# Transformer block: differential attention, mLSTM, gated feed-forward, per-layer gate, final norm

A Trainium2 kernel in Tile, and a series of changes to it. Each change is traced through the code, then its result is given.

The kernel keeps activations mostly as feature rows by token columns, and most projections are three-matmul products of high and low F32R parts, accumulated in PSUM over two 512-column halves. Each attention head loops over eight 128-row query blocks: scores land in `big` tiles, transposes and value products in `mid` tiles, and each group of four blocks is collected in one `oh` tile whose normalisation, `norm_tail`, runs later from the list `tails`. After head 2, `mlstm_gates` computes the mLSTM gate rows in tiles borrowed from the attention pool; mLSTM heads, merge, feed-forward groups and the gated final stage follow. DMAs are issued from SP, and the work is spread over PE, ACT, DVE and POOL. Tile inserts the semaphores from the reads and writes of each tile, and the `bufs` count of each tag limits how many of its tiles live at once.

## The inputs

The reference program's inputs, by name, type and shape:

~~~text
x: float32 [1, 1024, 1024]
p: float32 [1, 1, 1024, 256]
norm1_g: float32 [1, 1024]
w_in: float32 [1, 1024, 5640]
b_if: float32 [1, 8]
conv_m_w: float32 [1, 4, 1024]
lam_q1: float32 [1, 64]
lam_k1: float32 [1, 64]
lam_q2: float32 [1, 64]
lam_k2: float32 [1, 64]
da_norm_g: float32 [1, 128]
ml_norm_g: float32 [1, 128]
w_ya: float32 [1, 512, 1024]
w_yb: float32 [1, 512, 1024]
w_o: float32 [1, 1024, 1024]
norm2_g: float32 [1, 1024]
w_up: float32 [1, 1024, 5632]
conv_f_w: float32 [1, 3, 2816]
conv_f_b: float32 [1, 2816]
w_down: float32 [1, 2816, 1024]
w_ple: float32 [1, 256, 1024]
w_pg: float32 [1, 1024, 1024]
final_g: float32 [1024]
~~~

## The kernel

This version passes the check below.

~~~python
import math
from contextlib import ExitStack
import numpy as np
import concourse.bass as bass
import concourse.tile as tile
from concourse import mybir
from concourse._compat import with_exitstack
F32 = mybir.dt.float32
F32R = mybir.dt.float32r
AF = mybir.ActivationFunctionType
ALU = mybir.AluOpType
AX = mybir.AxisListType
PSUM = bass.MemoryType.PSUM
DRAM = bass.MemoryType.DRAM
P = 128
D = 1024
S = 1024
HALF = 512
KD = D // P
NTB = S // P
H = 4
CHUNK = 64
PLE = 256
D_FF = 2816
NFF = D_FF // P
PLE_TOK = 384
FF_GROUPS = (6, 6, 5, 5)
EPS = 1e-6
LAM_INIT = 0.8 - 0.6 * math.exp(-0.3 * 0)
NEG = -3.0e38
MASKED = -1.0e30
T_Q, T_K, T_VA, T_QM, T_KM, T_VM, T_OM, T_GA, T_GB = 0, 4, 8, 12, 16, 20, 24, 28, 36
_VEC_COLS = {}
_vec_n = 0
for _name, _w in (
    ("g1", KD), ("g2", KD), ("gf", KD),
    ("cm", 8 * 4), ("cf", NFF * 3), ("cb", NFF),
    ("gda", 1), ("gml", 1), ("bi", 1), ("bf", 1),
):
    _VEC_COLS[_name] = (_vec_n, _vec_n + _w)
    _vec_n += _w
N_VEC = _vec_n
@with_exitstack
def block_kernel(ctx: ExitStack, tc: tile.TileContext, a: dict, out: bass.AP):
    nc = tc.nc
    PE, ACT, DVE, POOL, SP = nc.tensor, nc.scalar, nc.vector, nc.gpsimd, nc.sync
    cst = ctx.enter_context(tc.tile_pool(name="cst", bufs=1))
    wp = ctx.enter_context(tc.tile_pool(name="wp", bufs=3))
    xp = ctx.enter_context(tc.tile_pool(name="xp", bufs=16))
    ps_ctx = ExitStack()
    pools = {}
    def psum_phase(tag, **bufs):
        ps_ctx.close()
        for kind, n in bufs.items():
            pools[kind] = ps_ctx.enter_context(tc.tile_pool(name=f"ps_{kind}_{tag}", bufs=n, space=PSUM))
    psum_phase("a", acc=2, mid=2, big=2)
    drp = ctx.enter_context(tc.tile_pool(name="drp", bufs=1, space=DRAM))
    vec = cst.tile([P, N_VEC], F32, tag="vec", name="vec")
    SP.dma_start(out=vec, in_=a["vecs"])
    ident = cst.tile([P, P], F32, tag="ident", name="ident")
    SP.dma_start(out=ident, in_=a["ident"])
    ones = cst.tile([P, P], F32, tag="ones", name="ones")
    DVE.memset(ones, 1.0)
    mhalf = cst.tile([P, NTB], F32, tag="mhalf", name="mhalf")
    DVE.memset(mhalf, -0.5)
    def v(name, i=0, n=1):
        lo = _VEC_COLS[name][0] + i
        return vec[:, lo:lo + n]
    def acc(name):
        return pools["acc"].tile([P, HALF], F32, tag="acc", name=name)
    def mid(name):
        return pools["mid"].tile([P, HALF], F32, tag="mid", name=name)
    def big(name):
        return pools["big"].tile([P, S], F32, tag="big", name=name)
    def half_slice(half):
        return slice(half * HALF, (half + 1) * HALF)
    def split(hi, lo, src, scale=None, lo_eng=None):
        if scale is None:
            ACT.activation(out=hi, in_=src, func=AF.Copy)
            (lo_eng or DVE).tensor_tensor(out=lo, in0=src, in1=hi.bitcast(F32), op=ALU.subtract)
        else:
            ACT.activation(out=hi, in_=src, func=AF.Copy, scale=scale)
            DVE.scalar_tensor_tensor(
                out=lo, in0=src, scalar=scale, in1=hi.bitcast(F32), op0=ALU.mult, op1=ALU.subtract)
    def load_w(dram, nk, cols=P, lo_eng=None):
        pieces = []
        k0 = 0
        while k0 < nk:
            n = min(4, nk - k0)
            wf = wp.tile([P, 4, P], F32, tag="wf", name="wf")
            wh = wp.tile([P, 4, P], F32R, tag="wh", name="wh")
            wl = wp.tile([P, 4, P], F32R, tag="wl", name="wl")
            SP.dma_start(out=wf[:, :n, :cols], in_=dram[:, k0:k0 + n, :])
            split(wh[:, :n, :cols], wl[:, :n, :cols], wf[:, :n, :cols], lo_eng=lo_eng or POOL)
            for k in range(n):
                pieces.append((wh[:, k, :cols], wl[:, k, :cols]))
            k0 += n
        return pieces
    def gemm_part(w, rhs, c, ps):
        n = len(w)
        for k in range(n):
            wh, wl = w[k]
            xh, xl = rhs[k]
            PE.matmul(ps, wh, xh[:, c], start=(k == 0), stop=False)
            PE.matmul(ps, wh, xl[:, c], start=False, stop=False)
            PE.matmul(ps, wl, xh[:, c], start=False, stop=(k == n - 1))
        return ps
    def gemm(w, rhs, name, evict, wide=False):
        pw = big(name) if wide else None
        for half in range(2):
            c = half_slice(half)
            evict(half, c, gemm_part(w, rhs, c, pw[:, c] if wide else acc(name)))
    def rms_cols(ss, dst, tbs, name):
        pcol = mid(f"pcol_{name}")
        n = len(tbs)
        for i, tb in enumerate(tbs):
            PE.matmul(pcol[:, i:i + 1], ss[:, i * P:(i + 1) * P], ones[:, 0:1], start=True, stop=True)
        ms = cst.tile([P, NTB], F32, tag="rms_ms", name="ms")
        DVE.tensor_scalar(out=ms[:, :n], in0=pcol[:, :n], scalar1=1.0 / D, scalar2=EPS, op0=ALU.mult, op1=ALU.add)
        POOL.tensor_tensor(out=dst[:, tbs[0]:tbs[0] + n], in0=ms[:, :n], in1=mhalf[:, :n], op=ALU.pow)
    def rms_bcast(cols, tbs, dst, name):
        for q in range(0, len(tbs), 4):
            pbc = mid(f"pbc_{name}")
            for i, tb in enumerate(tbs[q:q + 4]):
                dg = cst.tile([P, P], F32, tag="rms_dg", name="dg", bufs=2)
                DVE.tensor_scalar(out=dg, in0=ident, scalar1=cols[:, tb:tb + 1], scalar2=None, op0=ALU.mult)
                PE.matmul(pbc[:, i * P:(i + 1) * P], ones, dg, start=True, stop=True)
            n = len(tbs[q:q + 4])
            ACT.activation(out=dst[:, q * P:(q + n) * P], in_=pbc[:, :n * P], func=AF.Copy)
    def sumsq(ss, src, first, pool, n=S, eng=POOL):
        if first:
            ACT.activation(out=ss, in_=src, func=AF.Square)
        else:
            sq = pool.tile([P, n], F32, tag="sq", name="sq")
            ACT.activation(out=sq, in_=src, func=AF.Square)
            eng.tensor_tensor(out=ss, in0=ss, in1=sq, op=ALU.add)
    ALL_TB = list(range(NTB))
    rstd = cst.tile([P, S], F32, tag="rstd", name="rstd1")
    rcol = cst.tile([P, NTB], F32, tag="rcol", name="rcol")
    first = {t: load_w(a["w_in"][t], KD, lo_eng=DVE) for t in (T_Q, T_K)}
    xg = []
    with tc.tile_pool(name="ld", bufs=3) as ld:
        ss = ld.tile([P, S], F32, tag="ss", name="ss1", bufs=1)
        for k in range(KD):
            xt = ld.tile([P, S], F32, tag="xt", name="xt", bufs=6)
            SP.dma_start(out=xt, in_=a["xT"][k * P:(k + 1) * P, :])
            hi = xp.tile([P, S], F32R, tag="X", name="xh")
            lo = xp.tile([P, S], F32R, tag="X", name="xl")
            DVE.tensor_scalar(out=hi, in0=xt, scalar1=v("g1", k), scalar2=None, op0=ALU.mult)
            DVE.scalar_tensor_tensor(out=lo, in0=xt, scalar=v("g1", k), in1=hi.bitcast(F32),
                                     op0=ALU.mult, op1=ALU.subtract)
            sumsq(ss, xt, k == 0, ld, eng=DVE if k >= KD - 2 else POOL)
            xg.append((hi, lo))
        ahead = {}
        for t in (T_Q, T_K):
            pw = big("ps_k") if t == T_K else None
            ahead[t] = [gemm_part(first[t], xg, half_slice(half), pw[:, half_slice(half)] if pw is not None else acc("ps_q"))
                        for half in range(2)]
        rms_cols(ss, rcol, ALL_TB, "n1")
        rms_bcast(rcol, ALL_TB, rstd, "n1")
    def z_tile(t, name, evict):
        if t in ahead:
            for half, ps in enumerate(ahead.pop(t)):
                evict(half, half_slice(half), ps)
        else:
            gemm(load_w(a["w_in"][t], KD), xg, name, evict, wide=t == T_VA)
    def tok_tile(t, tmp, pool, tag, width, name, bufs):
        tk = pool.tile([P, NTB, width], F32, tag=tag, name=name, bufs=bufs)
        def evict(half, c, ps):
            fm = tmp()
            DVE.tensor_tensor(out=fm[:, c], in0=ps, in1=rstd[:, c], op=ALU.mult)
            pt = mid("pt")
            for i in range(4):
                PE.transpose(pt[:, i * P:(i + 1) * P], fm[:, (half * 4 + i) * P:(half * 4 + i + 1) * P], ident)
            ACT.activation(
                out=tk[:, half * 4:half * 4 + 4, 0:P],
                in_=pt.rearrange("p (a b) -> p a b", a=4), func=AF.Copy)
        z_tile(t, f"ps_{name}", evict)
        return tk
    mg = cst.tile([P, 3, 32], F32, tag="mg", name="mg")
    bc_d = drp.tile([2, 32, P], F32, tag="bc_d", name="bc_d")
    def mlstm_gates(at):
        small = at.tile([P, HALF], F32, tag="sw", name="gsmall", bufs=1)
        wgf = small[:, 0:64].rearrange("p (k g) -> p k g", k=KD)
        SP.dma_start(out=wgf, in_=a["w_g"])
        wg = at.tile([P, S], F32R, tag="qk", name="wg", bufs=NQK)
        POOL.memset(wg.bitcast(F32), 0.0)
        wg = wg.rearrange("p (k c) -> p k c", k=KD)
        split(wg[:, :, 0:8], wg[:, :, 8:16], wgf)
        g16 = at.tile([16, S], F32, tag="raw", name="g16", bufs=2)
        for half in range(2):
            c = half_slice(half)
            pgt = acc("pg")
            for k in range(KD):
                PE.matmul(pgt, wg[:, k, :], xg[k][0][:, c], start=(k == 0), stop=False)
                PE.matmul(pgt, wg[:, k, :], xg[k][1][:, c], start=False, stop=(k == KD - 1))
            ACT.activation(out=g16[:, c], in_=pgt[0:16, :], func=AF.Copy)
        pg = mid("pgT")
        for tb in range(NTB):
            PE.transpose(pg[:, tb * 16:(tb + 1) * 16], g16[:, tb * P:(tb + 1) * P], ident[0:16, 0:16])
        gl = small[:, 64:128].rearrange("p (t g) -> p t g", t=NTB)
        gc = small[:, 128:192].rearrange("p (g t) -> p g t", g=8)
        pgv = pg[:, :NTB * 16].rearrange("p (t g) -> p t g", t=NTB)
        ACT.activation(out=gl, in_=pgv[:, :, 8:16], func=AF.Copy)
        DVE.tensor_tensor(out=gl, in0=pgv[:, :, 0:8], in1=gl, op=ALU.add)
        DVE.tensor_tensor(
            out=gc, in0=gl.rearrange("p t g -> p g t"),
            in1=rcol.unsqueeze(1).to_broadcast([P, 8, NTB]), op=ALU.mult)
        rows_t = at.tile([32, S], F32, tag="raw", name="rows", bufs=2)
        rows = [rows_t[:, i * P:(i + 1) * P] for i in range(6)]
        gcf = small[:, 128:192]
        pr = mid("pr")
        PE.transpose(pr[0:32, 0:P], gcf[:, 0:32], ident)
        PE.transpose(pr[0:32, P:2 * P], gcf[:, 32:64], ident)
        ig, fx = rows[0], rows[1]
        DVE.tensor_scalar(out=ig, in0=pr[0:32, 0:P], scalar1=v("bi")[0:32], scalar2=None, op0=ALU.add)
        DVE.tensor_scalar(out=fx, in0=pr[0:32, P:2 * P], scalar1=v("bf")[0:32], scalar2=None, op0=ALU.add)
        y, z, z2, pz = rows[2:6]
        DVE.scalar_tensor_tensor(out=y, in0=fx, scalar=-1.0, in1=fx, op0=ALU.mult, op1=ALU.max)
        ACT.activation(out=y, in_=y, func=AF.Exp, scale=-1.0)
        DVE.tensor_scalar(out=z, in0=y, scalar1=2.0, scalar2=None, op0=ALU.add)
        DVE.reciprocal(out=z, in_=z)
        DVE.tensor_tensor(out=z, in0=z, in1=y, op=ALU.mult)
        DVE.tensor_tensor(out=z2, in0=z, in1=z, op=ALU.mult)
        DVE.tensor_scalar(out=pz, in0=z2, scalar1=1.0 / 15.0, scalar2=None, op0=ALU.mult)
        for d in (13, 11, 9, 7, 5, 3):
            DVE.scalar_tensor_tensor(out=pz, in0=pz, scalar=1.0 / d, in1=z2, op0=ALU.add, op1=ALU.mult)
        DVE.scalar_tensor_tensor(out=pz, in0=pz, scalar=1.0, in1=z, op0=ALU.add, op1=ALU.mult)
        DVE.tensor_scalar(out=fx, in0=fx, scalar1=0.0, scalar2=None, op0=ALU.min)
        DVE.scalar_tensor_tensor(out=fx, in0=pz, scalar=-2.0, in1=fx, op0=ALU.mult, op1=ALU.add)
        b, u, ml = rows[2], rows[0], rows[3]
        DVE.tensor_tensor_scan(out=b, data0=ones[0:32, :], data1=fx, initial=0.0, op0=ALU.mult, op1=ALU.add)
        DVE.tensor_tensor(out=u, in0=ig, in1=b, op=ALU.subtract)
        DVE.tensor_tensor_scan(out=ml, data0=u, data1=u, initial=NEG, op0=ALU.max, op1=ALU.max)
        pl = mid("pl")
        PE.transpose(pl[0:1, 0:32], ml[:, P - 1:P], ident[0:32, 0:32])
        PE.transpose(pl[0:1, 32:64], b[:, P - 1:P], ident[0:32, 0:32])
        el = small[0:1, 192:256]
        DVE.tensor_copy(out=el, in_=pl[0:1, 0:64])
        mp = rows_t[0:1, 6 * P:6 * P + 32]
        DVE.memset(mp, 0.0)
        for h in range(H):
            DVE.tensor_tensor_scan(
                out=mp[:, h * 8 + 1:h * 8 + 8], data0=el[:, h * 8:h * 8 + 7],
                data1=el[:, 32 + h * 8:32 + h * 8 + 7], initial=0.0, op0=ALU.max, op1=ALU.add)
        pc = mid("pc")
        PE.matmul(pc[0:32, 0:1], mp, ones[0:1, 0:1], start=True, stop=True)
        mpc = at.tile([32, 1], F32, tag="cc", name="mpc", bufs=3)
        DVE.tensor_copy(out=mpc, in_=pc[0:32, 0:1])
        nm_, bm, wi, em, wk = rows[4], rows[5], rows[1], rows[5], rows[2]
        DVE.tensor_scalar(out=nm_, in0=ml, scalar1=mpc, scalar2=-1.0, op0=ALU.max, op1=ALU.mult)
        DVE.tensor_tensor(out=bm, in0=b, in1=nm_, op=ALU.subtract)
        ACT.activation(out=wi, in_=nm_, func=AF.Exp, bias=mpc)
        ACT.activation(out=em, in_=bm, func=AF.Exp, scale=-1.0)
        ACT.activation(out=wk, in_=u, func=AF.Exp, bias=nm_[:, P - 1:P])
        SP.dma_start(out=bc_d[0], in_=nm_)
        SP.dma_start(out=bc_d[1], in_=wi)
        pt = mid("pt")
        for i, r in enumerate((u, wk, em)):
            PE.transpose(pt[:, i * 32:(i + 1) * 32], r, ident[0:32, 0:32])
        ACT.activation(out=mg.rearrange("p a b -> p (a b)"), in_=pt[:, 0:96], func=AF.Copy)
    vmp_ctx = ExitStack()
    vmp = vmp_ctx.enter_context(tc.tile_pool(name="vmp", bufs=4, side="right"))
    aop_ctx = ExitStack()
    aop = aop_ctx.enter_context(tc.tile_pool(name="aop", bufs=5, side="right"))
    NQK = 9
    aos = []
    with tc.tile_pool(name="att", bufs=1) as at:
        sc_ = at.tile([P, 256], F32, tag="raw", name="lamv", bufs=2)
        SP.dma_start(out=sc_, in_=a["lam"].partition_broadcast(P))
        tab_c = at.tile([P, S], F32, tag="tabc", name="tab_c")
        tab_s = at.tile([P, S], F32, tag="tabs", name="tab_s")
        SP.dma_start(out=tab_c, in_=a["rope_c"])
        SP.dma_start(out=tab_s, in_=a["rope_s"])
        lp = at.tile([P, 2, 64], F32, tag="oh", name="lp", bufs=2)
        lr = at.tile([P, 2], F32, tag="lr", name="lr")
        lv = sc_.rearrange("p (m two d) -> p m two d", m=2, two=2)
        DVE.tensor_tensor(out=lp, in0=lv[:, :, 0, :], in1=lv[:, :, 1, :], op=ALU.mult)
        DVE.tensor_reduce(out=lr, in_=lp, axis=AX.X, op=ALU.add)
        ACT.activation(out=lr, in_=lr, func=AF.Exp)
        neglam = at.tile([P, 1], F32, tag="neglam", name="neglam")
        DVE.tensor_tensor(out=neglam, in0=lr[:, 1:2], in1=lr[:, 0:1], op=ALU.subtract)
        DVE.tensor_scalar(out=neglam, in0=neglam, scalar1=-LAM_INIT, scalar2=None, op0=ALU.add)
        def raw_tile(name="raw"):
            return at.tile([P, S], F32, tag="raw", name=name, bufs=2)
        UP, DN = slice(0, 64), slice(64, 128)
        def qk_tile(name):
            return at.tile([P, S], F32R, tag="qk", name=name, bufs=NQK)
        def rope_evict(scale, split_parts):
            raw = raw_tile()
            def evict(half, c, ps):
                sw = at.tile([P, HALF], F32, tag="sw", name="sw", bufs=1)
                r = raw[:, c]
                DVE.scalar_tensor_tensor(out=r, in0=ps, scalar=scale, in1=rstd[:, c], op0=ALU.mult, op1=ALU.mult)
                for g in range(4):
                    o = g ^ 1
                    SP.dma_start(out=sw[g * 32:(g + 1) * 32, :], in_=raw[o * 32:(o + 1) * 32, c])
                POOL.tensor_tensor(out=r, in0=r, in1=tab_c[:, c], op=ALU.mult)
                DVE.tensor_tensor(out=sw, in0=sw, in1=tab_s[:, c], op=ALU.mult)
                DVE.tensor_tensor(out=r, in0=r, in1=sw, op=ALU.add)
                split_parts(raw, c)
            return evict
        def sub(out, in0, in1, eng=DVE):
            eng.tensor_tensor(out=out, in0=in0, in1=in1.bitcast(F32), op=ALU.subtract)
        def make_q(h):
            q0, q1 = qk_tile("q0"), qk_tile("q1")
            def parts(rt, c):
                ACT.activation(out=q0[UP, c], in_=rt[UP, c], func=AF.Copy)
                ACT.activation(out=q1[DN, c], in_=rt[DN, c], func=AF.Copy)
                sub(q0[DN, c], rt[UP, c], q0[UP, c])
                sub(q1[UP, c], rt[DN, c], q1[DN, c])
            z_tile(T_Q + h, "ps_q", rope_evict(0.125, parts))
            return q0, q1
        def make_k(h):
            k0, k1, kl = qk_tile("k0"), qk_tile("k1"), qk_tile("kl")
            def parts(rt, c):
                ACT.activation(out=k0[UP, c], in_=rt[UP, c], func=AF.Copy)
                ACT.activation(out=k1[DN, c], in_=rt[DN, c], func=AF.Copy)
                DVE.tensor_copy(out=k0[DN, c], in_=k0[UP, c].bitcast(F32))
                DVE.tensor_copy(out=k1[UP, c], in_=k1[DN, c].bitcast(F32))
                sub(kl[UP, c], rt[UP, c], k0[UP, c], POOL)
                sub(kl[DN, c], rt[DN, c], k1[DN, c])
            z_tile(T_K + h, "ps_k", rope_evict(1.0, parts))
            return (k0, k1), kl
        def make_va(h):
            return tok_tile(T_VA + h, raw_tile, aop, "va", P, "va", 5)
        def norm_tail(aoh, oh, s2, half):
            DVE.tensor_scalar(out=s2, in0=s2, scalar1=1.0 / P, scalar2=EPS, op0=ALU.mult, op1=ALU.add)
            POOL.tensor_tensor(out=s2, in0=s2, in1=mhalf[:, 0:4], op=ALU.pow)
            DVE.tensor_scalar(out=s2, in0=s2, scalar1=1.0 - LAM_INIT, scalar2=None, op0=ALU.mult)
            POOL.tensor_tensor(out=oh, in0=oh, in1=s2.unsqueeze(2).to_broadcast([P, 4, P]), op=ALU.mult)
            po = mid("po")
            for i in range(4):
                PE.transpose(po[:, i * P:(i + 1) * P], oh[:, i, :], ident)
            ACT.activation(out=aoh[:, half_slice(half)], in_=po, func=AF.Copy, scale=v("gda"))
        tails = []
        def attend(h, qs, ks, kl, va):
            aoh = aop.tile([P, S], F32, tag="va", name="aoh")
            for qb in range(NTB):
                nk = (qb + 1) * P
                qc = slice(qb * P, (qb + 1) * P)
                rs = at.tile([P, 2], F32, tag="rsum", name="rsum", bufs=3)
                nm = at.tile([P, 2], F32, tag="nmax", name="nmax", bufs=3)
                def scores(o, m, n0, n1):
                    r = (UP, DN)[m]
                    PE.matmul(o, qs[m][:, qc], ks[m][:, n0:n1], start=True, stop=False)
                    PE.matmul(o, qs[m][r, qc], kl[r, n0:n1], start=False, stop=True)
                def expo(m, e, s_):
                    ACT.activation(out=e, in_=s_, func=AF.Exp, bias=nm[:, m:m + 1], scale=1.0,
                                   accum_out=rs[:, m:m + 1])
                if nk <= HALF:
                    ps = big("ps_s").rearrange("p (m k) -> p m k", m=2)
                    for m in range(2):
                        scores(ps[:, m, 0:nk], m, 0, nk)
                    DVE.memset(ps[0:CHUNK, :, nk - CHUNK:nk], NEG)
                    DVE.tensor_reduce(out=nm, in_=ps[:, :, :nk], axis=AX.X, op=ALU.max, negate=True)
                    et = at.tile([P, S], F32, tag="e", name="e", bufs=4)
                    es = [et[:, 0:nk], et[:, HALF:HALF + nk]]
                    for m in range(2):
                        expo(m, es[m], ps[:, m, :nk])
                else:
                    es = []
                    for m in range(2):
                        ps = big("ps_s")
                        for n0 in range(0, nk, HALF):
                            n1 = min(nk, n0 + HALF)
                            scores(ps[:, n0:n1], m, n0, n1)
                        DVE.memset(ps[0:CHUNK, nk - CHUNK:nk], NEG)
                        DVE.tensor_reduce(out=nm[:, m:m + 1], in_=ps[:, :nk], axis=AX.X, op=ALU.max, negate=True)
                        et = at.tile([P, S], F32, tag="e", name="e", bufs=4)
                        expo(m, et[:, :nk], ps[:, :nk])
                        es.append(et[:, :nk])
                rr = at.tile([P, 2], F32, tag="rr", name="rr", bufs=3)
                DVE.reciprocal(out=rr, in_=rs)
                cc = at.tile([P, 1], F32, tag="cc", name="cc", bufs=3)
                DVE.scalar_tensor_tensor(out=cc, in0=rs[:, 0:1], scalar=neglam, in1=rr[:, 1:2],
                                         op0=ALU.mult, op1=ALU.mult)
                DVE.scalar_tensor_tensor(out=es[0], in0=es[1], scalar=cc, in1=es[0], op0=ALU.mult, op1=ALU.add)
                wT = at.tile([P, S], F32, tag="wT", name="wT", bufs=2)
                for j0 in range(0, qb + 1, 4):
                    j1 = min(qb + 1, j0 + 4)
                    pt = mid("pt")
                    for j in range(j0, j1):
                        PE.transpose(pt[:, (j - j0) * P:(j - j0 + 1) * P], es[0][:, j * P:(j + 1) * P], ident)
                    ACT.activation(out=wT[:, j0 * P:j1 * P], in_=pt[:, :(j1 - j0) * P], func=AF.Copy)
                pav = mid("pav")
                for j in range(qb + 1):
                    PE.matmul(pav[:, :P], wT[:, j * P:(j + 1) * P], va[:, j, :], start=(j == 0), stop=(j == qb))
                i = qb % 4
                if i == 0:
                    oh = at.tile([P, 4, P], F32, tag="oh", name="oh", bufs=2)
                    s2 = at.tile([P, 4], F32, tag="s2", name="s2", bufs=2)
                DVE.tensor_scalar(out=oh[:, i, :], in0=pav[:, :P], scalar1=rr[:, 0:1], scalar2=None, op0=ALU.mult)
                ACT.activation(out=es[0][:, 0:P], in_=oh[:, i, :], func=AF.Square, accum_out=s2[:, i:i + 1])
                if i == 3:
                    tails.append((aoh, oh, s2, qb // 4))
                if tails and (i == 1 or (qb == NTB - 1 and h == H - 1)):
                    norm_tail(*tails.pop())
            aos.append(aoh)
        qk = [(make_q(0), *make_k(0))]
        vas = [make_va(0)]
        for h in range(H):
            if h + 1 < H:
                qk.append((make_q(h + 1), *make_k(h + 1)))
            attend(h, *qk[h], vas[h])
            if h + 1 < H:
                vas.append(make_va(h + 1))
            if h == 2:
                mlstm_gates(at)
        v1s = []
        for h in range(H):
            v1 = tok_tile(T_VM + h, raw_tile, vmp, "vm", P + 1, "v1", 4)
            DVE.memset(v1[:, :, P:P + 1], 1.0)
            v1s.append(v1)
    yp_ctx = ExitStack()
    yp = yp_ctx.enter_context(tc.tile_pool(name="yp", bufs=16))
    ao_hl = []
    for h in range(H):
        hi = yp.tile([P, S], F32R, tag="y", name="aoh")
        lo = yp.tile([P, S], F32R, tag="y", name="aol")
        split(hi, lo, aos[h])
        ao_hl.append((hi, lo))
    aop_ctx.close()
    hm_hl = []
    ya = []
    with tc.tile_pool(name="mw", bufs=4) as mw:
        mask = mw.tile([P, P], F32, tag="mask", name="mask", bufs=1)
        SP.dma_start(out=mask, in_=a["mask"])
        def work(name, w=S):
            return mw.tile([P, w], F32, tag="m", name=name)
        def half_tile(name):
            return mw.tile([P, HALF], F32, tag="sg", name=name, bufs=2)
        def conv_silu(t, name, scale):
            cv = mw.tile([P, S], F32, tag="cv", name="cv", bufs=3)
            i = t - T_QM
            prev = []
            def evict(half, c, ps):
                zr = mw.tile([P, 3 + HALF], F32, tag="zr", name="zr", bufs=2)
                DVE.tensor_tensor(out=zr[:, 3:], in0=ps, in1=rstd[:, c], op=ALU.mult)
                if half:
                    DVE.tensor_copy(out=zr[:, 0:3], in_=prev[0][:, HALF:HALF + 3])
                prev.append(zr)
                o = cv[:, c]
                DVE.tensor_scalar(out=o, in0=zr[:, 3:], scalar1=v("cm", i * 4 + 3), scalar2=None, op0=ALU.mult)
                for j in (2, 1, 0):
                    d = 0 if half else 3 - j
                    DVE.scalar_tensor_tensor(out=o[:, d:], in0=zr[:, j + d:j + HALF], scalar=v("cm", i * 4 + j),
                                             in1=o[:, d:], op0=ALU.mult, op1=ALU.add)
                sg = half_tile("sg")
                ACT.activation(out=sg, in_=o, func=AF.Sigmoid)
                if scale is None:
                    POOL.tensor_tensor(out=o, in0=o, in1=sg, op=ALU.mult)
                else:
                    DVE.scalar_tensor_tensor(out=o, in0=o, scalar=scale, in1=sg, op0=ALU.mult, op1=ALU.mult)
            z_tile(t, f"ps_{name}", evict)
            return cv
        def gate_sigmoid(t, name, then, tile_of):
            def evict(half, c, ps):
                g = tile_of(c)
                DVE.tensor_tensor(out=g, in0=ps, in1=rstd[:, c], op=ALU.mult)
                ACT.activation(out=g, in_=g, func=AF.Sigmoid)
                then(half, c, g)
            z_tile(t, f"ps_{name}", evict)
        def mlstm_head(h):
            v1 = v1s[h]
            qT, kT = qks[h]
            g = slice(h * 8, h * 8 + 8)
            wb = work("wb")
            SP.dma_start(out=wb, in_=bc_d[1, g, :].rearrange("c t -> (c t)").partition_broadcast(P))
            dec = mw.tile([P, NTB], F32, tag="dec", name="dec", bufs=2)
            DVE.tensor_copy(out=dec, in_=wb.rearrange("p (c t) -> p c t", c=NTB)[:, :, P - 1])
            POOL.tensor_tensor(out=wb, in0=wb, in1=qT, op=ALU.mult)
            xb = work("xb")
            SP.dma_start(out=xb, in_=bc_d[0, g, :].rearrange("c t -> (c t)").partition_broadcast(P))
            xv = xb.rearrange("p (c t) -> p c t", c=NTB)
            POOL.tensor_tensor(out=xv, in0=xv, in1=mask.unsqueeze(1).to_broadcast([P, NTB, P]), op=ALU.add)
            for c in range(NTB):
                ACT.activation(out=xv[:, c, :], in_=xv[:, c, :], func=AF.Exp, bias=mg[:, 0, h * 8 + c:h * 8 + c + 1])
            kw = work("kw")
            pS = big("pS")
            pk = big("pk")
            for c in range(NTB):
                cs = slice(c * P, (c + 1) * P)
                PE.matmul(pS[:, cs], kT[:, cs], qT[:, cs], start=True, stop=True)
                PE.transpose(pk[:, cs], kT[:, cs], ident)
            DVE.tensor_tensor(out=xb, in0=pS, in1=xb, op=ALU.mult)
            DVE.tensor_tensor(
                out=kw.rearrange("p (c d) -> p c d", c=NTB), in0=pk.rearrange("p (c d) -> p c d", c=NTB),
                in1=mg[:, 1, g].unsqueeze(2).to_broadcast([P, NTB, P]), op=ALU.mult)
            num = work("num", NTB * (P + 1)).rearrange("p (c e) -> p c e", c=NTB)
            C = None
            for c in range(NTB):
                cs = slice(c * P, (c + 1) * P)
                pn = mid("pn")
                PE.matmul(pn[:, :P + 1], xb[:, cs], v1[:, c, :], start=True, stop=(c == 0))
                if c:
                    PE.matmul(pn[:, :P + 1], wb[:, cs], C, start=False, stop=True)
                ACT.activation(out=num[:, c, :], in_=pn[:, :P + 1], func=AF.Copy)
                if c < NTB - 1:
                    pc = mid("pc")
                    PE.matmul(pc[:, :P + 1], kw[:, cs], v1[:, c, :], start=True, stop=True)
                    Cn = mw.tile([P, P + 1], F32, tag="C", name="C", bufs=2)
                    if c == 0:
                        DVE.tensor_copy(out=Cn, in_=pc[:, :P + 1])
                    else:
                        DVE.scalar_tensor_tensor(out=Cn, in0=C, scalar=dec[:, c:c + 1], in1=pc[:, :P + 1],
                                                 op0=ALU.mult, op1=ALU.add)
                    C = Cn
            def col(name):
                return mw.tile([P, NTB], F32, tag=name, name=name, bufs=2)
            rd, mu, var = col("rd"), col("mu"), col("var")
            DVE.scalar_tensor_tensor(out=rd, in0=num[:, :, P], scalar=-1.0, in1=num[:, :, P], op0=ALU.mult, op1=ALU.max)
            DVE.tensor_tensor(out=rd, in0=rd, in1=mg[:, 2, g], op=ALU.max)
            DVE.reciprocal(out=rd, in_=rd)
            DVE.tensor_reduce(out=mu, in_=num[:, :, 0:P], axis=AX.X, op=ALU.add)
            DVE.tensor_scalar(out=mu, in0=mu, scalar1=-1.0 / P, scalar2=None, op0=ALU.mult)
            DVE.tensor_tensor(out=num[:, :, 0:P], in0=num[:, :, 0:P],
                              in1=mu.unsqueeze(2).to_broadcast([P, NTB, P]), op=ALU.add)
            POOL.tensor_tensor(out=num[:, :, 0:P], in0=num[:, :, 0:P],
                               in1=rd.unsqueeze(2).to_broadcast([P, NTB, P]), op=ALU.mult)
            for c in range(NTB):
                ACT.activation(out=xb[:, c * P:(c + 1) * P], in_=num[:, c, 0:P], func=AF.Square, accum_out=var[:, c:c + 1])
            DVE.tensor_scalar(out=var, in0=var, scalar1=1.0 / P, scalar2=EPS, op0=ALU.mult, op1=ALU.add)
            POOL.tensor_tensor(out=var, in0=var, in1=mhalf, op=ALU.pow)
            POOL.tensor_tensor(out=num[:, :, 0:P], in0=num[:, :, 0:P],
                               in1=var.unsqueeze(2).to_broadcast([P, NTB, P]), op=ALU.mult)
            return num
        def mlstm_out(h, num):
            om = vmp.tile([P, NTB, P + 1], F32, tag="vm", name="om").rearrange("p a b -> p (a b)")
            hi = yp.tile([P, S], F32R, tag="y", name="hmh")
            lo = yp.tile([P, S], F32R, tag="y", name="hml")
            def finish(half, c, om):
                pt = mid("pt")
                for i in range(4):
                    PE.transpose(pt[:, i * P:(i + 1) * P], num[:, half * 4 + i, 0:P], ident)
                DVE.scalar_tensor_tensor(out=om, in0=pt, scalar=v("gml"), in1=om, op0=ALU.mult, op1=ALU.mult)
                split(hi[:, c], lo[:, c], om)
            gate_sigmoid(T_OM + h, "om", finish, lambda c: om[:, c])
            hm_hl.append((hi, lo))
        def y_a(j):
            t = yp.tile([P, S], F32, tag="y", name="ya")
            gemm(load_w(a["w_ya"][j], 4), ao_hl, "ps_ya",
                 lambda half, c, ps: ACT.activation(out=t[:, c], in_=ps, func=AF.Copy))
            ya.append(t)
        def make_qk(h):
            return conv_silu(T_QM + h, "qm", None), conv_silu(T_KM + h, "km", P ** -0.5)
        qks = [make_qk(0)]
        for j in range(KD):
            y_a(j)
        for h in range(H):
            num = mlstm_head(h)
            for j in (2 * h, 2 * h + 1):
                gate_sigmoid(
                    T_GA + j, "ga",
                    lambda half, c, g: POOL.tensor_tensor(out=ya[j][:, c], in0=ya[j][:, c], in1=g, op=ALU.mult),
                    lambda c: half_tile("sga"))
            mlstm_out(h, num)
            if h + 1 < H:
                qks.append(make_qk(h + 1))
    vmp_ctx.close()
    merged = []
    with tc.tile_pool(name="cp", bufs=8) as cp:
        sgb = []
        for j in range(KD):
            t = cp.tile([P, S], F32, tag="sgb", name="sgb")
            gate_sigmoid(T_GB + j, "gb", lambda half, c, g: None, lambda c: t[:, c])
            sgb.append(t)
        psum_phase("c", acc=6, mid=2)
        for j in range(KD):
            hi = xp.tile([P, S], F32R, tag="X", name="mh")
            lo = xp.tile([P, S], F32R, tag="X", name="ml")
            def evict(half, c, ps):
                DVE.tensor_tensor(out=sgb[j][:, c], in0=ps, in1=sgb[j][:, c], op=ALU.mult)
                DVE.tensor_tensor(out=ya[j][:, c], in0=sgb[j][:, c], in1=ya[j][:, c], op=ALU.add)
                split(hi[:, c], lo[:, c], ya[j][:, c])
            gemm(load_w(a["w_yb"][j], 4), hm_hl, "ps_yb", evict)
            merged.append((hi, lo))
    yp_ctx.close()
    xr = ctx.enter_context(tc.tile_pool(name="xr", bufs=8))
    hp = ctx.enter_context(tc.tile_pool(name="hp", bufs=16))
    x1, h2 = [], []
    with tc.tile_pool(name="n2", bufs=2) as n2:
        ss = n2.tile([P, S], F32, tag="ss", name="ss2", bufs=1)
        for j in range(KD):
            t = xr.tile([P, S], F32, tag="x1", name="x1")
            SP.dma_start(out=t, in_=a["xT"][j * P:(j + 1) * P, :])
            hi = hp.tile([P, S], F32R, tag="h", name="h2h")
            lo = hp.tile([P, S], F32R, tag="h", name="h2l")
            def evict(half, c, ps):
                DVE.tensor_tensor(out=t[:, c], in0=ps, in1=t[:, c], op=ALU.add)
                split(hi[:, c], lo[:, c], t[:, c], scale=v("g2", j))
                sumsq(ss[:, c], t[:, c], j == 0, n2, HALF)
            gemm(load_w(a["w_o"][j], KD), merged, "ps_o", evict)
            x1.append(t)
            h2.append((hi, lo))
        rms_cols(ss, rcol, ALL_TB, "n2")
        rms_bcast(rcol, ALL_TB, rstd, "n2")
    with tc.tile_pool(name="ff", bufs=2) as ff:
        f0 = 0
        for gn in FF_GROUPS:
            gated = []
            for t in range(f0, f0 + gn):
                ac = ff.tile([P, S], F32, tag="ac", name="ac")
                prev = []
                def evict_a(half, c, ps):
                    ar = ff.tile([P, 2 + HALF], F32, tag="ar", name="ar")
                    DVE.tensor_tensor(out=ar[:, 2:], in0=ps, in1=rstd[:, c], op=ALU.mult)
                    if half:
                        DVE.tensor_copy(out=ar[:, 0:2], in_=prev[0][:, HALF:HALF + 2])
                    prev.append(ar)
                    o = ac[:, c]
                    DVE.tensor_scalar(out=o, in0=ar[:, 2:], scalar1=v("cf", t * 3 + 2), scalar2=v("cb", t),
                                      op0=ALU.mult, op1=ALU.add)
                    for j in (1, 0):
                        d = 0 if half else 2 - j
                        DVE.scalar_tensor_tensor(out=o[:, d:], in0=ar[:, j + d:j + HALF], scalar=v("cf", t * 3 + j),
                                                 in1=o[:, d:], op0=ALU.mult, op1=ALU.add)
                    ACT.activation(out=o, in_=o, func=AF.Gelu_apprx_tanh)
                    POOL.tensor_tensor(out=o, in0=o, in1=rstd[:, c], op=ALU.mult)
                gemm(load_w(a["w_up"][t], KD), h2, "ps_a", evict_a)
                hi = xp.tile([P, S], F32R, tag="X", name="gh")
                lo = xp.tile([P, S], F32R, tag="X", name="gl")
                def evict_g(half, c, ps):
                    DVE.tensor_tensor(out=ac[:, c], in0=ps, in1=ac[:, c], op=ALU.mult)
                    split(hi[:, c], lo[:, c], ac[:, c])
                gemm(load_w(a["w_up"][NFF + t], KD), h2, "ps_g", evict_g)
                gated.append((hi, lo))
            for j in range(KD):
                gemm(load_w(a["w_down"][j][:, f0:f0 + gn, :], gn), gated, "ps_d",
                     lambda half, c, ps: DVE.tensor_tensor(out=x1[j][:, c], in0=ps, in1=x1[j][:, c], op=ALU.add))
            f0 += gn
    with tc.tile_pool(name="fin", bufs=2) as fp:
        ph = []
        for k in range(PLE // P):
            hi = fp.tile([P, S], F32R, tag="ph", name="ph")
            lo = fp.tile([P, S], F32R, tag="pl", name="pl")
            for half in range(2):
                c = half_slice(half)
                t = wp.tile([P, HALF], F32, tag="wf", name="pf")
                SP.dma_start(out=t, in_=a["pT"][k * P:(k + 1) * P, c])
                split(hi[:, c], lo[:, c], t)
            ph.append((hi, lo))
        def load_wpg(j):
            hi = xp.tile([P, KD, P], F32R, tag="X", name="wpgh")
            lo = xp.tile([P, KD, P], F32R, tag="X", name="wpgl")
            for k in range(0, KD, 4):
                wf = wp.tile([P, 4, P], F32, tag="wf", name="wf")
                SP.dma_start(out=wf, in_=a["w_pg"][j][:, k:k + 4, :])
                split(hi[:, k:k + 4, :], lo[:, k:k + 4, :], wf)
            return [(hi[:, k, :], lo[:, k, :]) for k in range(KD)]
        wpg = []
        x2 = []
        for j in range(KD):
            hi = hp.tile([P, S], F32R, tag="h", name="x2h")
            lo = hp.tile([P, S], F32R, tag="h", name="x2l")
            for half in range(2):
                c = half_slice(half)
                split(hi[:, c], lo[:, c], x1[j][:, c])
            x2.append((hi, lo))
        def final_norm(ss, t0, t1):
            n = t1 - t0
            tbs = list(range(t0 // P, t1 // P))
            rms_cols(ss, rcol, tbs, "n3")
            rb = fp.tile([P, PLE_TOK], F32, tag="sg", name="rb")
            rms_bcast(rcol, tbs, rb, "n3")
            for j in range(KD):
                o = x1[j][:, t0:t1]
                DVE.scalar_tensor_tensor(out=o, in0=o, scalar=v("gf", j), in1=rb[:, :n], op0=ALU.mult, op1=ALU.mult)
                SP.dma_start(out=out[j * P:(j + 1) * P, t0:t1], in_=o)
        pending = None
        for t0, t1 in ((0, 384), (384, 768), (768, 1024)):
            n = t1 - t0
            c = slice(t0, t1)
            ss = fp.tile([P, PLE_TOK], F32, tag="ss", name="ss3")
            for j in range(KD):
                wple = load_w(a["w_ple"][j], PLE // P, lo_eng=DVE)
                if t0 == 0:
                    wpg.append(load_wpg(j))
                pg = gemm_part(wpg[j], x2, c, acc("ps_pg")[:, :n])
                sg = fp.tile([P, PLE_TOK], F32, tag="sg", name="sgp")[:, :n]
                ACT.activation(out=sg, in_=pg, func=AF.Sigmoid)
                pp = gemm_part(wple, ph, c, acc("ps_p")[:, :n])
                DVE.tensor_tensor(out=sg, in0=pp, in1=sg, op=ALU.mult)
                DVE.tensor_tensor(out=x1[j][:, c], in0=x1[j][:, c], in1=sg, op=ALU.add)
                if j == 0:
                    ACT.activation(out=ss[:, :n], in_=x1[j][:, c], func=AF.Square)
                else:
                    ACT.activation(out=sg, in_=x1[j][:, c], func=AF.Square)
                    DVE.tensor_tensor(out=ss[:, :n], in0=ss[:, :n], in1=sg, op=ALU.add)
                if j == 3 and pending:
                    final_norm(*pending)
            pending = (ss, t0, t1)
        final_norm(*pending)
    ps_ctx.close()
def _tiles(w, order=None):
    k, n = w.shape
    return np.ascontiguousarray(w.reshape(k // P, P, n // P, P).transpose(2, 1, 0, 3))
def _cols(vv):
    return np.ascontiguousarray(vv.reshape(-1, P).T)
def _layout(inp):
    f = {k: np.asarray(x) for k, x in inp.items()}
    w_in = f["w_in"][0]
    e = -np.arange(0, 64, 2, dtype=np.float32) / np.float32(64)
    inv = (10000.0 ** e.astype(np.float64)).astype(np.float32)
    ang = (np.arange(S, dtype=np.float32)[:, None] * inv[None, :]).astype(np.float64)
    cos, sin = np.cos(ang).astype(np.float32).T, np.sin(ang).astype(np.float32).T
    w_main = np.concatenate([w_in[:, :3584], w_in[:, 3592:]], axis=1)
    vecs = np.zeros((P, N_VEC), np.float32)
    def put(name, arr):
        lo, hi = _VEC_COLS[name]
        vecs[:arr.shape[0], lo:hi] = arr
    put("g1", _cols(f["norm1_g"][0]))
    put("g2", _cols(f["norm2_g"][0]))
    put("gf", _cols(f["final_g"]))
    put("cm", f["conv_m_w"][0].reshape(4, 8, P).transpose(2, 1, 0).reshape(P, 32))
    put("cf", f["conv_f_w"][0].reshape(3, NFF, P).transpose(2, 1, 0).reshape(P, NFF * 3))
    put("cb", _cols(f["conv_f_b"][0]))
    put("gda", f["da_norm_g"][0].reshape(P, 1))
    put("gml", f["ml_norm_g"][0].reshape(P, 1))
    put("bi", np.repeat(f["b_if"][0, :4], 8).reshape(32, 1))
    put("bf", np.repeat(f["b_if"][0, 4:], 8).reshape(32, 1))
    s_ = np.arange(P)
    return {
        "vecs": vecs,
        "ident": np.eye(P, dtype=np.float32),
        "mask": np.where(s_[:, None] <= s_[None, :], 0.0, MASKED).astype(np.float32),
        "rope_c": np.ascontiguousarray(np.tile(cos, (4, 1))),
        "rope_s": np.ascontiguousarray(np.tile(np.concatenate([-sin, sin], 0), (2, 1))),
        "lam": np.concatenate([f[n][0] for n in ("lam_q1", "lam_k1", "lam_q2", "lam_k2")]),
        "xT": np.ascontiguousarray(f["x"][0].T),
        "pT": np.ascontiguousarray(f["p"][0, 0].T),
        "w_in": _tiles(w_main),
        "w_g": np.ascontiguousarray(w_in[:, 3584:3592].reshape(KD, P, 8).transpose(1, 0, 2)),
        "w_ya": _tiles(f["w_ya"][0]),
        "w_yb": _tiles(f["w_yb"][0]),
        "w_o": _tiles(f["w_o"][0]),
        "w_up": _tiles(f["w_up"][0]),
        "w_down": _tiles(f["w_down"][0]),
        "w_ple": _tiles(f["w_ple"][0]),
        "w_pg": _tiles(f["w_pg"][0]),
    }
def kernel(**inputs):
    import concourse.bacc as _bacc
    from concourse.bass_utils import run_bass_kernel_spmd as _run
    nc = _bacc.Bacc("TRN2", target_bir_lowering=False, num_devices=1)
    arrays = _layout(inputs)
    aps = {
        k: nc.dram_tensor(k, x.shape, mybir.dt.from_np(x.dtype), kind="ExternalInput").ap()
        for k, x in arrays.items()
    }
    out = nc.dram_tensor("out_0_dram", (D, S), F32, kind="ExternalOutput").ap()
    with tile.TileContext(nc) as tc:
        block_kernel(tc, aps, out)
    r = _run(nc, [arrays], core_ids=[0])
    return np.ascontiguousarray(r.results[0]["out_0_dram"].T)[None]
~~~

## The check

Each version is built for the chip and then run in the instruction-level simulator with its race detector on. The run must end, and the outputs must be finite and agree with the reference within bounds. A version can fail by a data race (a PSUM bank conflict among them), a semaphore race, a deadlock, NaN or inf, wrong values, a read of memory that it has not written, or a refusal by the build. The simulator fills memory that was never written with NaN and refuses most reads of bytes that still belong to an earlier tile. Tile gives a tile its slot at its first write; tiles of one tag take their slots in the order in which the code first writes them, while other ready work may be reordered; a deadlock over slots is found when the kernel is built.

## Change 1, to the kernel above

~~~diff
--- before.py
+++ after.py
@@ -198,8 +198,8 @@
         pg = mid("pgT")
         for tb in range(NTB):
             PE.transpose(pg[:, tb * 16:(tb + 1) * 16], g16[:, tb * P:(tb + 1) * P], ident[0:16, 0:16])
-        gl = small[:, 64:128].rearrange("p (t g) -> p t g", t=NTB)
-        gc = small[:, 128:192].rearrange("p (g t) -> p g t", g=8)
+        gl = at.tile([P, NTB, 8], F32, tag="oh", name="gl", bufs=2)
+        gc = at.tile([P, 8, NTB], F32, tag="oh", name="gc", bufs=2)
         pgv = pg[:, :NTB * 16].rearrange("p (t g) -> p t g", t=NTB)
         ACT.activation(out=gl, in_=pgv[:, :, 8:16], func=AF.Copy)
         DVE.tensor_tensor(out=gl, in0=pgv[:, :, 0:8], in1=gl, op=ALU.add)
~~~

The change gives `gl` and `gc` in `mlstm_gates` their own tiles under tag `oh`, where they were column ranges of `small`. Two things are to be checked: whether `gl` and `gc` can each get one of the two `oh` slots given the attention tiles live at that call, and whether the bytes that `gcf` reads are those the multiply into `gc` writes.

`attend` writes one `oh` from `qb` 0 and another from `qb` 4, and `norm_tail` is called at `i == 1`. The second `oh` of head 2 is therefore popped at `qb` 1 of head 3, while `mlstm_gates(at)` is called before head 3. That `oh` keeps one of two slots. `gl` takes the other and holds it until the multiply by `rcol` reads it, and that multiply is the first write of `gc`.

The pending `oh` is last read by the transposes into `po`, a `mid` tile. Tag `mid` has two slots, and head 3's `pav` of `qb` 0 and `qb` 1 are first written before `po`. Both wait for the `DVE.tensor_scalar` into head 3's `oh`, which comes after `gc` in tag `oh`. So `gc` waits for `po`, `po` for a `pav`, and `pav` for an `oh` behind `gc`.

`gcf = small[:, 128:192]` is unchanged, so it reads columns that the multiply no longer writes. This second fault needs a run; slots are settled while building, so the circle is met first.

Verdict: it deadlocks.

Result: the version deadlocked.

~~~text
DeadlockException: Deadlock detected!
Tile gc_2293 (needed by I-2296, InstTensorTensor from kernel.py::206) is waiting for a slot of tag 'oh' of pool 'att' (bufs=2); all of that tag's slots are held by gl_2292, oh_2006.
Tile rr_2453 (needed by I-2454, InstReciprocal from kernel.py::374) is waiting for a slot of tag 'rr' (without tag= or offset=, a tile's tag is its name) of pool 'att' (bufs=3); all of that tag's slots are held by rr_2360, rr_2387, rr_2424.
Tile e_2481 (needed by I-2482, InstActivation from kernel.py::349) is waiting for a slot of tag 'e' (without tag= or offset=, a tile's tag is its name) of pool 'att' (bufs=4); all of that tag's slots are held by e_2357, e_2384, e_2421, e_2450.
[cut]
~~~

## Change 2, to the kernel above

~~~diff
--- before.py
+++ after.py
@@ -127,13 +127,13 @@
                 PE.matmul(pbc[:, i * P:(i + 1) * P], ones, dg, start=True, stop=True)
             n = len(tbs[q:q + 4])
             ACT.activation(out=dst[:, q * P:(q + n) * P], in_=pbc[:, :n * P], func=AF.Copy)
-    def sumsq(ss, src, first, pool, n=S, eng=POOL):
+    def sumsq(ss, src, first, pool, n=S):
         if first:
             ACT.activation(out=ss, in_=src, func=AF.Square)
         else:
             sq = pool.tile([P, n], F32, tag="sq", name="sq")
             ACT.activation(out=sq, in_=src, func=AF.Square)
-            eng.tensor_tensor(out=ss, in0=ss, in1=sq, op=ALU.add)
+            POOL.tensor_tensor(out=ss, in0=ss, in1=sq, op=ALU.add)
     ALL_TB = list(range(NTB))
     rstd = cst.tile([P, S], F32, tag="rstd", name="rstd1")
     rcol = cst.tile([P, NTB], F32, tag="rcol", name="rcol")
@@ -149,21 +149,13 @@
             DVE.tensor_scalar(out=hi, in0=xt, scalar1=v("g1", k), scalar2=None, op0=ALU.mult)
             DVE.scalar_tensor_tensor(out=lo, in0=xt, scalar=v("g1", k), in1=hi.bitcast(F32),
                                      op0=ALU.mult, op1=ALU.subtract)
-            sumsq(ss, xt, k == 0, ld, eng=DVE if k >= KD - 2 else POOL)
+            sumsq(ss, xt, k == 0, ld)
             xg.append((hi, lo))
-        ahead = {}
-        for t in (T_Q, T_K):
-            pw = big("ps_k") if t == T_K else None
-            ahead[t] = [gemm_part(first[t], xg, half_slice(half), pw[:, half_slice(half)] if pw is not None else acc("ps_q"))
-                        for half in range(2)]
         rms_cols(ss, rcol, ALL_TB, "n1")
         rms_bcast(rcol, ALL_TB, rstd, "n1")
     def z_tile(t, name, evict):
-        if t in ahead:
-            for half, ps in enumerate(ahead.pop(t)):
-                evict(half, half_slice(half), ps)
-        else:
-            gemm(load_w(a["w_in"][t], KD), xg, name, evict, wide=t == T_VA)
+        w = first.pop(t, None) or load_w(a["w_in"][t], KD)
+        gemm(w, xg, name, evict, wide=t in (T_K, T_VA))
     def tok_tile(t, tmp, pool, tag, width, name, bufs):
         tk = pool.tile([P, NTB, width], F32, tag=tag, name=name, bufs=bufs)
         def evict(half, c, ps):
@@ -180,8 +172,7 @@
     mg = cst.tile([P, 3, 32], F32, tag="mg", name="mg")
     bc_d = drp.tile([2, 32, P], F32, tag="bc_d", name="bc_d")
     def mlstm_gates(at):
-        small = at.tile([P, HALF], F32, tag="sw", name="gsmall", bufs=1)
-        wgf = small[:, 0:64].rearrange("p (k g) -> p k g", k=KD)
+        wgf = at.tile([P, KD, 8], F32, tag="oh", name="wgf", bufs=2)
         SP.dma_start(out=wgf, in_=a["w_g"])
         wg = at.tile([P, S], F32R, tag="qk", name="wg", bufs=NQK)
         POOL.memset(wg.bitcast(F32), 0.0)
@@ -198,8 +189,8 @@
         pg = mid("pgT")
         for tb in range(NTB):
             PE.transpose(pg[:, tb * 16:(tb + 1) * 16], g16[:, tb * P:(tb + 1) * P], ident[0:16, 0:16])
-        gl = small[:, 64:128].rearrange("p (t g) -> p t g", t=NTB)
-        gc = small[:, 128:192].rearrange("p (g t) -> p g t", g=8)
+        gl = at.tile([P, NTB, 8], F32, tag="oh", name="gl", bufs=2)
+        gc = at.tile([P, 8, NTB], F32, tag="oh", name="gc", bufs=2)
         pgv = pg[:, :NTB * 16].rearrange("p (t g) -> p t g", t=NTB)
         ACT.activation(out=gl, in_=pgv[:, :, 8:16], func=AF.Copy)
         DVE.tensor_tensor(out=gl, in0=pgv[:, :, 0:8], in1=gl, op=ALU.add)
@@ -208,7 +199,7 @@
             in1=rcol.unsqueeze(1).to_broadcast([P, 8, NTB]), op=ALU.mult)
         rows_t = at.tile([32, S], F32, tag="raw", name="rows", bufs=2)
         rows = [rows_t[:, i * P:(i + 1) * P] for i in range(6)]
-        gcf = small[:, 128:192]
+        gcf = gc.rearrange("p g t -> p (g t)")
         pr = mid("pr")
         PE.transpose(pr[0:32, 0:P], gcf[:, 0:32], ident)
         PE.transpose(pr[0:32, P:2 * P], gcf[:, 32:64], ident)
@@ -235,7 +226,7 @@
         pl = mid("pl")
         PE.transpose(pl[0:1, 0:32], ml[:, P - 1:P], ident[0:32, 0:32])
         PE.transpose(pl[0:1, 32:64], b[:, P - 1:P], ident[0:32, 0:32])
-        el = small[0:1, 192:256]
+        el = at.tile([1, 64], F32, tag="sw", name="el", bufs=1)
         DVE.tensor_copy(out=el, in_=pl[0:1, 0:64])
         mp = rows_t[0:1, 6 * P:6 * P + 32]
         DVE.memset(mp, 0.0)
@@ -576,6 +567,9 @@
             gemm(load_w(a["w_yb"][j], 4), hm_hl, "ps_yb", evict)
             merged.append((hi, lo))
     yp_ctx.close()
+    if "dbg" in a:
+        for h in range(KD):
+            SP.dma_start(out=a["dbg"][h], in_=ya[h])
     xr = ctx.enter_context(tc.tile_pool(name="xr", bufs=8))
     hp = ctx.enter_context(tc.tile_pool(name="hp", bufs=16))
     x1, h2 = [], []
@@ -640,15 +634,15 @@
                 SP.dma_start(out=t, in_=a["pT"][k * P:(k + 1) * P, c])
                 split(hi[:, c], lo[:, c], t)
             ph.append((hi, lo))
-        def load_wpg(j):
+        wpg = []
+        for j in range(KD):
             hi = xp.tile([P, KD, P], F32R, tag="X", name="wpgh")
             lo = xp.tile([P, KD, P], F32R, tag="X", name="wpgl")
             for k in range(0, KD, 4):
                 wf = wp.tile([P, 4, P], F32, tag="wf", name="wf")
                 SP.dma_start(out=wf, in_=a["w_pg"][j][:, k:k + 4, :])
                 split(hi[:, k:k + 4, :], lo[:, k:k + 4, :], wf)
-            return [(hi[:, k, :], lo[:, k, :]) for k in range(KD)]
-        wpg = []
+            wpg.append([(hi[:, k, :], lo[:, k, :]) for k in range(KD)])
         x2 = []
         for j in range(KD):
             hi = hp.tile([P, S], F32R, tag="h", name="x2h")
@@ -674,8 +668,6 @@
             ss = fp.tile([P, PLE_TOK], F32, tag="ss", name="ss3")
             for j in range(KD):
                 wple = load_w(a["w_ple"][j], PLE // P, lo_eng=DVE)
-                if t0 == 0:
-                    wpg.append(load_wpg(j))
                 pg = gemm_part(wpg[j], x2, c, acc("ps_pg")[:, :n])
                 sg = fp.tile([P, PLE_TOK], F32, tag="sg", name="sgp")[:, :n]
                 ACT.activation(out=sg, in_=pg, func=AF.Sigmoid)
~~~

The change drops the early T_Q and T_K matmuls, gives `wgf`, `gl`, `gc` and `el` their own tiles, loads all `wpg` weights up front and adds an optional `dbg` output. Two things are to be checked: whether the sixteen `X` tiles of the `wpg` loop all get slots, and whether the two `oh` slots serve `wgf`, `gl`, `gc` and every attention tile then live.

Tag `X` of `xp` has 16 slots, and the `wpg` loop writes 8 `wpgh` and 8 `wpgl` tiles. The `X` tiles before them are the `gated` pairs, whose readers, the `w_down` matmuls, all stand earlier in the code. Each new tile is filled by `split` from a `wf` tile and waits for no later line, so all 16 get slots.

At the call of `mlstm_gates(at)`, `tails` holds the second `oh` of head 2, which `norm_tail` reads only at `qb` 1 of head 3. It keeps one of two `oh` slots. `wgf` takes the other and frees it after `split`; then `gl` takes it. `gl` is last read by the multiply whose output is `gc`, so both slots are held when `gc` needs one.

The pending `oh` is freed by the transposes into `po`, of tag `mid`. In that tag `pr` is first written before `po`, and `pr` transposes `gcf`, now `gc.rearrange("p g t -> p (g t)")`. Thus `gc` waits for `oh`, `oh` for `po`, `po` for `pr`, and `pr` for `gc`.

Verdict: it deadlocks.

Result: the version deadlocked.

~~~text
DeadlockException: Deadlock detected!
Tile gc_2293 (needed by I-2296, InstTensorTensor from kernel.py::197) is waiting for a slot of tag 'oh' of pool 'att' (bufs=2); all of that tag's slots are held by gl_2292, oh_2006.
Tile rsum_2442 (needed by I-2452, InstActivation from kernel.py::340) is waiting for a slot of tag 'rsum' (without tag= or offset=, a tile's tag is its name) of pool 'att' (bufs=3); all of that tag's slots are held by rsum_2349, rsum_2376, rsum_2413.
Tile ps_s_2484 (needed by I-2485, InstMatmult from kernel.py::337) is waiting for a slot of tag 'big' of pool 'ps_big_a' (bufs=2); all of that tag's slots are held by ps_s_2444, ps_s_2475.
Tile ps_v1_2772 (needed by I-2773, InstMatmult from kernel.py::104) is waiting for a slot of tag 'acc' of pool 'ps_acc_a' (bufs=2); all of that tag's slots are held by ps_v1_2692, ps_v1_2725.
[cut]
~~~

## Change 3, to the kernel above

~~~diff
--- before.py
+++ after.py
@@ -149,21 +149,13 @@
             DVE.tensor_scalar(out=hi, in0=xt, scalar1=v("g1", k), scalar2=None, op0=ALU.mult)
             DVE.scalar_tensor_tensor(out=lo, in0=xt, scalar=v("g1", k), in1=hi.bitcast(F32),
                                      op0=ALU.mult, op1=ALU.subtract)
-            sumsq(ss, xt, k == 0, ld, eng=DVE if k >= KD - 2 else POOL)
+            sumsq(ss, xt, k == 0, ld)
             xg.append((hi, lo))
-        ahead = {}
-        for t in (T_Q, T_K):
-            pw = big("ps_k") if t == T_K else None
-            ahead[t] = [gemm_part(first[t], xg, half_slice(half), pw[:, half_slice(half)] if pw is not None else acc("ps_q"))
-                        for half in range(2)]
         rms_cols(ss, rcol, ALL_TB, "n1")
         rms_bcast(rcol, ALL_TB, rstd, "n1")
     def z_tile(t, name, evict):
-        if t in ahead:
-            for half, ps in enumerate(ahead.pop(t)):
-                evict(half, half_slice(half), ps)
-        else:
-            gemm(load_w(a["w_in"][t], KD), xg, name, evict, wide=t == T_VA)
+        w = first.pop(t, None) or load_w(a["w_in"][t], KD)
+        gemm(w, xg, name, evict, wide=t in (T_K, T_VA))
     def tok_tile(t, tmp, pool, tag, width, name, bufs):
         tk = pool.tile([P, NTB, width], F32, tag=tag, name=name, bufs=bufs)
         def evict(half, c, ps):
~~~

The change removes the `ahead` matmuls, so `z_tile` runs T_Q and T_K from the weights kept in `first`, and the `ld` loop's sums all go to POOL. Two things are to be checked: whether the four weight pieces in `first` can pass through the three `wh` and `wl` slots, and whether `ps_k`, now allocated in `z_tile`, gets its `big` slot.

`load_w` with `nk` equal to 8 makes two pieces, so `first` holds four `wh` and four `wl` tiles against three slots each. The fourth pair waits for the first pair, T_Q's rows `k` 0 to 3. Those are read by `gemm` inside `make_q(0)`, which needs the two T_Q pieces, `xg` and two `acc` tiles, one per half, against two slots. `xg` comes from `xt` and `vec` on DVE, independent of the fourth pair, and ready work may pass a write that waits. After `k` 3 of the second half the first pair is free, and T_K's second piece is written.

`wide=t in (T_K, T_VA)` holds for `t` 4 and 8, which are head 0 only. `ps_k` is thus the first tile of tag `big`, with two slots empty, and head 0's value tile takes the other. Each is 4 KiB, two banks; a half is 512 fp32, one bank, so the second half's `start` clears only its own bank. The evictions read `rstd`, written earlier by `rms_bcast`, and wait for no score tile, so their reads free the slot for which a later score tile waits.

Verdict: it passes the check.

Result: the version passed the check.

## Change 4, to the kernel above

~~~diff
--- before.py
+++ after.py
@@ -324,16 +324,6 @@
             return (k0, k1), kl
         def make_va(h):
             return tok_tile(T_VA + h, raw_tile, aop, "va", P, "va", 5)
-        def norm_tail(aoh, oh, s2, half):
-            DVE.tensor_scalar(out=s2, in0=s2, scalar1=1.0 / P, scalar2=EPS, op0=ALU.mult, op1=ALU.add)
-            POOL.tensor_tensor(out=s2, in0=s2, in1=mhalf[:, 0:4], op=ALU.pow)
-            DVE.tensor_scalar(out=s2, in0=s2, scalar1=1.0 - LAM_INIT, scalar2=None, op0=ALU.mult)
-            POOL.tensor_tensor(out=oh, in0=oh, in1=s2.unsqueeze(2).to_broadcast([P, 4, P]), op=ALU.mult)
-            po = mid("po")
-            for i in range(4):
-                PE.transpose(po[:, i * P:(i + 1) * P], oh[:, i, :], ident)
-            ACT.activation(out=aoh[:, half_slice(half)], in_=po, func=AF.Copy, scale=v("gda"))
-        tails = []
         def attend(h, qs, ks, kl, va):
             aoh = aop.tile([P, S], F32, tag="va", name="aoh")
             for qb in range(NTB):
@@ -386,16 +376,18 @@
                 pav = mid("pav")
                 for j in range(qb + 1):
                     PE.matmul(pav[:, :P], wT[:, j * P:(j + 1) * P], va[:, j, :], start=(j == 0), stop=(j == qb))
-                i = qb % 4
-                if i == 0:
-                    oh = at.tile([P, 4, P], F32, tag="oh", name="oh", bufs=2)
-                    s2 = at.tile([P, 4], F32, tag="s2", name="s2", bufs=2)
-                DVE.tensor_scalar(out=oh[:, i, :], in0=pav[:, :P], scalar1=rr[:, 0:1], scalar2=None, op0=ALU.mult)
-                ACT.activation(out=es[0][:, 0:P], in_=oh[:, i, :], func=AF.Square, accum_out=s2[:, i:i + 1])
-                if i == 3:
-                    tails.append((aoh, oh, s2, qb // 4))
-                if tails and (i == 1 or (qb == NTB - 1 and h == H - 1)):
-                    norm_tail(*tails.pop())
+                oh = at.tile([P, P], F32, tag="oh", name="oh", bufs=2)
+                DVE.tensor_scalar(out=oh, in0=pav[:, :P], scalar1=rr[:, 0:1], scalar2=None, op0=ALU.mult)
+                s2 = at.tile([P, 1], F32, tag="s2", name="s2", bufs=3)
+                osq = at.tile([P, P], F32, tag="osq", name="osq", bufs=2)
+                ACT.activation(out=osq, in_=oh, func=AF.Square, accum_out=s2)
+                DVE.tensor_scalar(out=s2, in0=s2, scalar1=1.0 / P, scalar2=EPS, op0=ALU.mult, op1=ALU.add)
+                rn = at.tile([P, 1], F32, tag="rn", name="rn", bufs=3)
+                POOL.tensor_tensor(out=rn, in0=s2, in1=mhalf[:, 0:1], op=ALU.pow)
+                DVE.tensor_scalar(out=oh, in0=oh, scalar1=rn, scalar2=1.0 - LAM_INIT, op0=ALU.mult, op1=ALU.mult)
+                po = mid("po")
+                PE.transpose(po[:, :P], oh, ident)
+                ACT.activation(out=aoh[:, qc], in_=po[:, :P], func=AF.Copy, scale=v("gda"))
             aos.append(aoh)
         qk = [(make_q(0), *make_k(0))]
         vas = [make_va(0)]
@@ -519,7 +511,8 @@
             POOL.tensor_tensor(out=num[:, :, 0:P], in0=num[:, :, 0:P],
                                in1=rd.unsqueeze(2).to_broadcast([P, NTB, P]), op=ALU.mult)
             for c in range(NTB):
-                ACT.activation(out=xb[:, c * P:(c + 1) * P], in_=num[:, c, 0:P], func=AF.Square, accum_out=var[:, c:c + 1])
+                sq = mw.tile([P, P], F32, tag="sq", name="sq", bufs=1)
+                ACT.activation(out=sq, in_=num[:, c, 0:P], func=AF.Square, accum_out=var[:, c:c + 1])
             DVE.tensor_scalar(out=var, in0=var, scalar1=1.0 / P, scalar2=EPS, op0=ALU.mult, op1=ALU.add)
             POOL.tensor_tensor(out=var, in0=var, in1=mhalf, op=ALU.pow)
             POOL.tensor_tensor(out=num[:, :, 0:P], in0=num[:, :, 0:P],
~~~

The change normalises and transposes each attention block within its own `qb` step, replacing the deferred `norm_tail`, and sends the discarded squares to new `osq` and `sq` tiles. Two things are to be checked: whether the `mw` pool with its added `sq` tile fits in SBUF beside the open pools, and whether `oh` and `po` get slots in every `qb` step.

With `aop` closed, `mw` stands beside `cst` (7,232 B a partition, tiles padded to 32 B), `wp` (9 × 2,048), `xp` and `yp` (16 × 4,096 each) and `vmp` (4 × 4,128), which is 173,248 B. `mw` held 38,912 B; one `sq` of 512 B makes 39,424, and the sum is 212,672. The Trainium skill's SBUF page gives 224 KiB less 16 KiB of DMA scratch, about 208 KiB, so the pool fits. `att` shrinks: `oh` falls from 4,096 to 1,024 B, while `osq`, `rn` and `s2` add 1,152. `sq` has no reader, so its one slot is reusable after each Square.

Each `qb` writes one `oh`. The Square, the scaling and the transpose into `po` read it in the same step, and ACT then copies `po` into `aoh[:, qc]`. `pav` may wait for an `oh` slot held by one of the two previous steps. Those tiles end at `po` tiles that precede this `pav` in tag `mid`, so they already have slots. No `oh` outlives its step, and at `mlstm_gates(at)` none is pending.

Verdict: it passes the check.

Result: the version passed the check.

## Change 5, on top of change 3

~~~diff
--- before.py
+++ after.py
@@ -127,13 +127,13 @@
                 PE.matmul(pbc[:, i * P:(i + 1) * P], ones, dg, start=True, stop=True)
             n = len(tbs[q:q + 4])
             ACT.activation(out=dst[:, q * P:(q + n) * P], in_=pbc[:, :n * P], func=AF.Copy)
-    def sumsq(ss, src, first, pool, n=S, eng=POOL):
+    def sumsq(ss, src, first, pool, n=S):
         if first:
             ACT.activation(out=ss, in_=src, func=AF.Square)
         else:
             sq = pool.tile([P, n], F32, tag="sq", name="sq")
             ACT.activation(out=sq, in_=src, func=AF.Square)
-            eng.tensor_tensor(out=ss, in0=ss, in1=sq, op=ALU.add)
+            POOL.tensor_tensor(out=ss, in0=ss, in1=sq, op=ALU.add)
     ALL_TB = list(range(NTB))
     rstd = cst.tile([P, S], F32, tag="rstd", name="rstd1")
     rcol = cst.tile([P, NTB], F32, tag="rcol", name="rcol")
@@ -190,8 +190,8 @@
         pg = mid("pgT")
         for tb in range(NTB):
             PE.transpose(pg[:, tb * 16:(tb + 1) * 16], g16[:, tb * P:(tb + 1) * P], ident[0:16, 0:16])
-        gl = small[:, 64:128].rearrange("p (t g) -> p t g", t=NTB)
-        gc = small[:, 128:192].rearrange("p (g t) -> p g t", g=8)
+        gl = at.tile([P, NTB, 8], F32, tag="oh", name="gl", bufs=2)
+        gc = at.tile([P, 8, NTB], F32, tag="oh", name="gc", bufs=2)
         pgv = pg[:, :NTB * 16].rearrange("p (t g) -> p t g", t=NTB)
         ACT.activation(out=gl, in_=pgv[:, :, 8:16], func=AF.Copy)
         DVE.tensor_tensor(out=gl, in0=pgv[:, :, 0:8], in1=gl, op=ALU.add)
@@ -568,6 +568,9 @@
             gemm(load_w(a["w_yb"][j], 4), hm_hl, "ps_yb", evict)
             merged.append((hi, lo))
     yp_ctx.close()
+    if "dbg" in a:
+        for h in range(KD):
+            SP.dma_start(out=a["dbg"][h], in_=ya[h])
     xr = ctx.enter_context(tc.tile_pool(name="xr", bufs=8))
     hp = ctx.enter_context(tc.tile_pool(name="hp", bufs=16))
     x1, h2 = [], []
~~~

The change fixes the adding engine of `sumsq` to POOL, makes `gl` and `gc` tiles of tag `oh`, and adds an optional `dbg` output of `ya`. Two things are to be checked: whether `gcf` takes its data from memory that holds the product written to `gc`, and whether `gl` and `gc` both obtain `oh` slots beside the attention tiles then live.

`gcf = small[:, 128:192]` stands as in the version it starts from, and the transposes into `pr` read it. The multiply by `rcol` now writes `gc`, a separate tile; `small` itself receives only the `w_g` DMA in columns 0:64 and `el` in 192:256. Columns 128:192 hold no product, a fault that needs a run to show. Slots are settled earlier, while the kernel is built.

`tails` still holds head 2's second `oh` when `mlstm_gates(at)` is called, since `norm_tail` pops it at `qb` 1 of head 3. It fills one of two `oh` slots and `gl` the other, and `gl` is freed only by the multiply that is the first write of `gc`.

Because `gcf` lies in `small`, the later `mid` tiles do not wait for `gc`, and head 3 reaches its `pav` tiles. Those of `qb` 0 and 1 fill both `mid` slots until DVE writes head 3's `oh`, which follows `gc`. `po`, next in `mid`, gets no slot, so head 2's `oh` is never read out, and `gc` waits on it.

Verdict: it deadlocks.

Result: the version deadlocked.

~~~text
DeadlockException: Deadlock detected!
Tile gc_2293 (needed by I-2296, InstTensorTensor from kernel.py::198) is waiting for a slot of tag 'oh' of pool 'att' (bufs=2); all of that tag's slots are held by gl_2292, oh_2006.
Tile rr_2453 (needed by I-2454, InstReciprocal from kernel.py::366) is waiting for a slot of tag 'rr' (without tag= or offset=, a tile's tag is its name) of pool 'att' (bufs=3); all of that tag's slots are held by rr_2360, rr_2387, rr_2424.
Tile e_2481 (needed by I-2482, InstActivation from kernel.py::341) is waiting for a slot of tag 'e' (without tag= or offset=, a tile's tag is its name) of pool 'att' (bufs=4); all of that tag's slots are held by e_2357, e_2384, e_2421, e_2450.
[cut]
~~~
